# A change to a kernel

A Trainium2 kernel in Tile for eight cores. Each change is traced through the code before it is run; then its result is given, and at the end why.

## The inputs

From the reference program:

~~~python
D_MODEL = 2048
BATCH = 1
SEQ = 512
DEPTH = 1
HEAD_DIM = 64
ATT_WIDTH = 1024
RWKV_WIDTH = 1024
MIX_WIDTH = ATT_WIDTH + RWKV_WIDTH
N_ATT_HEADS = ATT_WIDTH // HEAD_DIM
N_RWKV_HEADS = RWKV_WIDTH // HEAD_DIM
DIL_PATTERNS = ((128, 1), (512, 4), (2048, 16))
ATT_BLOCK = 128
ROPE_THETA = 10000.0
DECAY_LORA = 64
AAA_LORA = 64
GATE_LORA = 160
NORM_EPS = 1e-5
LNX_EPS = 64e-5
SHIFT_WIDTH = 3 * RWKV_WIDTH + DECAY_LORA + AAA_LORA + GATE_LORA
IN_WIDTH = 4 * ATT_WIDTH + SHIFT_WIDTH + RWKV_WIDTH
kernel_name = 'hymba_rwkv7_dilated_attention_hybrid'
_first_inputs = setup_float32
_narrow_inputs = setup_float32
~~~

The reference program's inputs, by name, type and shape, before any split over the cores:

~~~text
x: bfloat16 [1, 512, 2048]
norm_g: bfloat16 [1, 2048]
w_in: bfloat16 [1, 2048, 8480]
shift_mu: bfloat16 [1, 3360]
w0: bfloat16 [1, 1024]
w2: bfloat16 [1, 64, 1024]
a0: bfloat16 [1, 1024]
a2: bfloat16 [1, 64, 1024]
g2: bfloat16 [1, 160, 1024]
k_k: bfloat16 [1, 1024]
k_a: bfloat16 [1, 1024]
r_k: bfloat16 [1, 16, 64]
lnx_g: bfloat16 [1, 1024]
lnx_b: bfloat16 [1, 1024]
w_out: bfloat16 [1, 2048, 2048]
final_g: bfloat16 [2048]
~~~

## The kernel

This version passes the check below.

~~~python
import math
import ml_dtypes
import numpy as np
import concourse.bass as bass
from concourse import mybir
BF = mybir.dt.bfloat16
F32 = mybir.dt.float32
AF = mybir.ActivationFunctionType
ALU = mybir.AluOpType
AX = mybir.AxisListType
G8 = [list(range(8))]
EIGHT = ("core_a", "core_b", "hbm")
C = 64
NCH = 8
KAPPA = 0.5 * math.exp(-0.5)
def input_shard_spec():
    return {
        "w0": (None, EIGHT),
        "w2": (None, None, EIGHT),
        "a0": (None, EIGHT),
        "a2": (None, None, EIGHT),
        "g2": (None, None, EIGHT),
        "k_k": (None, EIGHT),
        "k_a": (None, EIGHT),
        "r_k": (None, EIGHT, None),
        "lnx_g": (None, EIGHT),
        "lnx_b": (None, EIGHT),
    }
def _bf_consts():
    p = np.arange(128)
    h, s = p // 64, p % 64
    parts = {}
    parts["stack"] = (s[:, None] == np.arange(64)[None, :]).astype(np.float32)
    rot = np.zeros((128, 128), np.float32)
    for m in range(128):
        if m % 64 < 32:
            rot[m + 32, m] = -1.0
        else:
            rot[m - 32, m] = 1.0
    parts["rotk"] = rot
    same = (h[:, None] == h[None, :]).astype(np.float32)
    parts["cstack"] = parts["stack"] - 1.0 / 64
    t = s
    ma = -1.0 * same * (s[:, None] < t[None, :])
    mr = same * (s[:, None] <= t[None, :])
    parts["maskar"] = np.concatenate([ma, mr], axis=1)
    for lv in range(1, 7):
        b, hb = 2**lv, 2 ** (lv - 1)
        parts[f"lm{lv}"] = (
            same
            * ((s[:, None] // b) == (t[None, :] // b))
            * ((s[:, None] // hb) % 2 == 0)
            * ((t[None, :] // hb) % 2 == 1)
        )
    rel = p[:, None] + 384 - np.arange(512)[None, :]
    n = (
        ((rel >= 0) & (rel <= 128)).astype(np.float32)
        + ((rel >= 0) & (rel % 4 == 0))
        + ((rel >= 0) & (rel % 16 == 0))
    )
    parts["abias"] = np.where(n > 0, np.log(np.maximum(n, 1.0)) / 0.625, -1e30)
    return parts
def _f32_consts():
    p = np.arange(128)
    parts = {}
    inv = 10000.0 ** (-np.arange(0, 64, 2, dtype=np.float32) / 64.0)
    ang = np.arange(512, dtype=np.float32)[None, :] * inv[p % 32][:, None]
    parts["cos"] = np.cos(ang)
    parts["sin"] = np.sin(ang)
    return parts
def _pack(parts, dt):
    off, o = {}, 0
    for k, v in parts.items():
        off[k] = (o, v.shape[1])
        o += v.shape[1]
    return np.concatenate([np.asarray(v, np.float32) for v in parts.values()], axis=1).astype(dt), off
def kernel(tc, ins, outs):
    nc = tc.nc
    x = ins["x"][0]
    W = ins["w_in"][0]
    WO = ins["w_out"][0]
    out = outs[0][0]
    cb_np, cbo = _pack(_bf_consts(), ml_dtypes.bfloat16)
    cf_np, cfo = _pack(_f32_consts(), np.float32)
    idf_d = nc.inline_tensor(np.eye(128).astype(np.float32), name="idfconst")
    pair_np = (np.arange(128)[:, None] // 2 == np.arange(128)[None, :] // 2).astype(np.float32)
    pair_d = nc.inline_tensor(pair_np, name="pairconst")
    mk_d = nc.inline_tensor(np.repeat((np.arange(8) > 0).astype(np.float32)[:, None], 128, axis=1), name="mkconst")
    id_d = nc.inline_tensor(np.eye(128).astype(ml_dtypes.bfloat16), name="idconst")
    cb_d = nc.inline_tensor(cb_np, name="cbconst")
    cf_d = nc.inline_tensor(cf_np, name="cfconst")
    from contextlib import ExitStack
    with ExitStack() as es:
        P = es.enter_context(tc.sbuf_pool(name="main", bufs=1))
        P2 = es.enter_context(tc.sbuf_pool(name="rot2", bufs=2))
        P4 = es.enter_context(tc.sbuf_pool(name="rot4", bufs=4))
        P3 = es.enter_context(tc.sbuf_pool(name="rot3", bufs=3))
        PWT = es.enter_context(tc.sbuf_pool(name="wts", bufs=3))
        PW = es.enter_context(tc.psum_pool(name="pwork", bufs=3))
        PA = es.enter_context(tc.psum_pool(name="patt", bufs=2))
        PP = es.enter_context(tc.psum_pool(name="pproj", bufs=2))
        PO = es.enter_context(tc.psum_pool(name="py", bufs=1))
        def wk(shape=(128, 512), dt=F32):
            return PW.tile(list(shape), dt, name="wk", tag="wk")
        def wa(shape=(128, 512), dt=F32):
            return PA.tile(list(shape), dt, name="wa", tag="wa")
        pid = nc.sync.partition_id()
        cb = P.tile([128, cb_np.shape[1]], BF, name="cb")
        cf = P.tile([128, cf_np.shape[1]], F32, name="cf")
        def cB(k):
            o, n = cbo[k]
            return cb[:, o : o + n]
        def cF(k):
            o, n = cfo[k]
            return cf[:, o : o + n]
        identt = P.tile([128, 128], BF, name="identt")
        ident = identt[:]
        xo = P.tile([128, 1024], BF, name="xo", tag="T1")
        xp = P.tile([16, 128], BF, name="xp")
        mk = P.tile([128, 1], F32, name="mk")
        pairs = P.tile([128, 128], F32, name="pairs")
        nc.sync.dma_start(out=xo[:], in_=x[bass.ds(pid * 64, 64), :].rearrange("t (h c) -> (t h) c", h=2))
        eps = P.tile([128, 1], F32, name="eps")
        nc.vector.memset(eps[:], 1e-5)
        ones16 = P.tile([16, 128], F32, name="ones16")
        nc.vector.memset(ones16[:], 1.0)
        rr = P.tile([128, 2], F32, name="rr")
        nc.scalar.activation(out=rr[:, 0:1], in_=eps[:], func=AF.Sqrt)
        nc.sync.dma_start(out=xp[:], in_=x[bass.ds((pid * 64 + 511) % 512, 1), :].rearrange("o (k p) -> (o k) p", p=128))
        nc.scalar.dma_start(out=ident, in_=id_d[:, :])
        nc.scalar.dma_start(out=pairs[:], in_=pair_d[:, :])
        identf = P.tile([128, 128], F32, name="identf")
        gnrow = P.tile([16, 128], BF, name="gnrow")
        vrow = P.tile([16, 128], BF, name="vrow")
        nc.scalar.dma_start(out=gnrow[:], in_=ins["norm_g"][0].rearrange("(k p) -> k p", p=128))
        nc.scalar.dma_start(out=identf[:], in_=idf_d[:, :])
        mu = ins["shift_mu"][0]
        MU_R, MU_K, MU_V, MU_L, W0_, A0_, KK_, KA_, RK_, LG_, LB_ = 0, 1, 2, 3, 6, 7, 8, 9, 10, 11, 12
        nc.sync.dma_start(
            out=vrow[0:3, :], in_=mu[0:3072].rearrange("(a n) -> a n", a=3)[:, bass.ds(pid * 128, 128)])
        nc.gpsimd.dma_start(out=vrow[3:5, :], in_=mu[3072:3328].rearrange("(a n) -> a n", a=2))
        nc.gpsimd.dma_start(out=vrow[5:6, :], in_=mu[3232:3360].rearrange("(a n) -> a n", a=1))
        for i, k_ in ((KK_, "k_k"), (W0_, "w0"), (A0_, "a0"), (KA_, "k_a"), (LG_, "lnx_g"), (LB_, "lnx_b")):
            nc.gpsimd.dma_start(out=vrow[i : i + 1, :], in_=ins[k_][:, :])
        nc.gpsimd.dma_start(out=vrow[RK_ : RK_ + 1, :], in_=ins["r_k"].rearrange("o h c -> o (h c)"))
        xrt = P.tile([128, 8 * 512 + 32], F32, name="xr")
        xres = P.tile([128, 4, 256], BF, name="xres")
        def load_w(base, n, nm, dyn=True, parts=2, after=None):
            t = PWT.tile([128, 16, n], BF, name=nm, tag="w") if dyn else P.tile([128, 16, n], BF, name=nm, tag="L")
            if after is not None:
                nc.vector.tensor_copy(out=t[0:1, 0:16:8, 0:1], in_=after)
            src = (W[:, bass.ds(pid * n + base, n)] if dyn else W[:, base : base + n]).rearrange("(k p) n -> p k n", p=128)
            st = 16 // parts
            for i in range(parts):
                nc.sync.dma_start(out=t[:, i * st : i * st + st, :], in_=src[:, i * st : i * st + st, :])
            return t
        U0 = 4096
        w_lora = load_w(U0 + 3072, 288, "w_lora", dyn=False, parts=2)
        nc.sync.dma_start(out=mk[:], in_=mk_d[bass.ds(pid, 1), :].rearrange("o p -> p o"))
        w_u_k = PWT.tile([128, 16, 128], BF, name="w_uk", tag="w")
        uk_src = W[:, bass.ds(pid * 128 + U0 + 1024, 128)].rearrange("(k p) n -> p k n", p=128)
        def load_uk(a):
            for h in range(2):
                q = 8 * h + 4 * a
                nc.sync.dma_start(out=w_u_k[:, q : q + 4, :], in_=uk_src[:, q : q + 4, :])
        load_uk(0)
        w2p = P.tile([128, 128], BF, name="w2p")
        a2p = P.tile([128, 128], BF, name="a2p")
        g2a = P.tile([128, 128], BF, name="g2a")
        g2b = P.tile([128, 128], BF, name="g2b")
        nc.gpsimd.memset(w2p[:], 0.0)
        nc.gpsimd.memset(a2p[:], 0.0)
        nc.gpsimd.memset(g2b[:], 0.0)
        nc.sync.dma_start(out=w2p[0:64, :], in_=ins["w2"][0])
        nc.sync.dma_start(out=a2p[64:128, :], in_=ins["a2"][0])
        ps_gn = wk((128, 16))
        nc.tensor.matmul(ps_gn[:], lhsT=gnrow[:], rhs=ident[0:16, 0:16], start=True, stop=True)
        gf = P.tile([128, 16], F32, name="gf")
        nc.vector.tensor_copy(out=gf[:], in_=ps_gn[:])
        mhalf = P.tile([128, 8], F32, name="mhalf")
        nc.gpsimd.memset(mhalf[:], -0.5)
        ones_f = P.tile([128, 512], BF, name="ones_f")
        nc.gpsimd.memset(ones_f[:], 1.0)
        AR = P.tile([128, NCH, 3, 128], BF, name="AR")
        Bbd = P.tile([128, NCH, 128], BF, name="Bbd")
        Kbd = P.tile([128, NCH, 128], BF, name="Kbd")
        Vbd = P.tile([128, NCH, 128], BF, name="Vbd")
        Ybd = P.tile([128, NCH, 128], BF, name="Ybd")
        kz = P.tile([128, 2, 512], BF, name="kz")
        for tt_ in (AR, Bbd, Kbd, Vbd, Ybd, kz):
            nc.vector.memset(tt_[:], 0.0)
        nc.gpsimd.tensor_copy(out=AR[:, :, 2, :], in_=ident.unsqueeze(1).to_broadcast([128, NCH, 128]))
        front = es.enter_context(ExitStack())
        front.enter_context(tc.manual_schedule(engines={mybir.EngineType.PE, mybir.EngineType.Pool, mybir.EngineType.DVE, mybir.EngineType.Activation}))
        st = P.tile([128, 513], F32, name="st")
        nc.gpsimd.memset(st[:, 0:1], 0.0)
        hsel = P.tile([128, 2], BF, name="hsel")
        nc.gpsimd.memset(hsel[:], 0.0)
        nc.gpsimd.memset(hsel[0:64, 0:1], 1.0)
        nc.gpsimd.memset(hsel[64:128, 1:2], 1.0)
        brk = P.tile([128, 128], BF, name="brk")
        nc.gpsimd.memset(brk[:], 0.0)
        nc.gpsimd.memset(brk[0:64, 0:64], 1.0)
        nc.gpsimd.memset(brk[64:128, 64:128], 1.0)
        sxj = P.tile([128, 1024], BF, name="sxj", tag="T3")
        ssx = P.tile([128, 1], F32, name="ssx")
        spx = P.tile([16, 1], F32, name="spx")
        spj = P.tile([16, 128], BF, name="spj")
        nc.scalar.activation(out=sxj[:], in_=xo[:], func=AF.Square, accum_out=ssx[:])
        nc.scalar.activation(out=spj[:], in_=xp[:], func=AF.Square, accum_out=spx[:])
        ps_s = wk((128, 2))
        nc.tensor.matmul(ps_s[:, 0:1], lhsT=pairs[:], rhs=ssx[:], start=True, stop=True)
        nc.tensor.matmul(ps_s[:, 1:2], lhsT=ones16[:], rhs=spx[:], start=True, stop=True)
        nc.scalar.activation(out=rr[:], in_=ps_s[:], func=AF.Sqrt, scale=1.0 / 2048, bias=eps[:])
        nc.vector.reciprocal(out=rr[:], in_=rr[:])
        tanhw = P.tile([16, 1], F32, name="tanhw")
        nc.scalar.activation(out=tanhw[:], in_=spx[:], func=AF.Tanh)
        ps_p = PP.tile([128, 16], F32, name="psp", tag="proj")
        nc.tensor.matmul(ps_p[:], lhsT=xp[:], rhs=ident[0:16, 0:16], start=True, stop=True)
        xs = P.tile([128, 1024], BF, name="xs", tag="T2")
        ht = P.tile([128, 16, 64], BF, name="ht")
        hl = P.tile([128, 16, 65], BF, name="hl")
        xT = P.tile([128, 4, 8, 4, 64], BF, name="xT")
        lg = P.tile([128, 8, 3, 64], BF, name="lg")
        mga = P.tile([128, 2, 8, 256], BF, name="mga")
        mgr = P.tile([128, 2, 8, 256], BF, name="mgr")
        cc = es.enter_context(tc.collective(replica_groups=G8, shared_outs=[xT[:], lg[:], mga[:], mgr[:], xrt[:]], sems=13))
        free_sems = list(cc.sems)
        def gather(dst, src):
            rv = free_sems.pop(0)
            inc = cc.remote_dma_broadcast_einops(dst, src, remote_sem=rv, repeat="R p f -> S p R f")
            cc.wait_inc(rv, inc, acquire=[dst])
        ps_t = []
        for a in range(2):
            nc.vector.tensor_scalar(out=xs[:, a * 512 : a * 512 + 512], in0=xo[:, a * 512 : a * 512 + 512], scalar1=rr[:, 0:1], scalar2=None, op0=ALU.mult)
            ps_t.append(wk((128, 4, 128), BF))
            for j in range(4):
                nc.tensor.transpose(out=ps_t[a][:, j, :], in_=xs[:, a * 512 + j * 128 : a * 512 + j * 128 + 128], identity=ident)
        for a in range(2):
            for h in range(2):
                q = 2 * h + a
                nc.vector.tensor_tensor(
                    out=ht[:, 4 * q : 4 * q + 4, :], in0=ps_t[a][:].rearrange("p k (t h) -> p k t h", h=2)[:, :, :, h],
                    in1=gf[:, 4 * q : 4 * q + 4].unsqueeze(2).to_broadcast([128, 4, 64]), op=ALU.mult)
                gather(xT[:, q].rearrange("p r k t -> p r (k t)"), ht[:, 4 * q : 4 * q + 4, :].rearrange("p k t -> p (k t)"))
            if a == 0:
                nc.vector.tensor_copy(out=w_u_k[0:1, 4:13:8, 0:1], in_=ht[0:1, 0:16:8, 0:1])
                load_uk(1)
        nc.vector.tensor_tensor(out=rr[:, 1:2], in0=rr[:, 1:2], in1=mk[:], op=ALU.mult)
        nc.vector.scalar_tensor_tensor(out=hl[:, :, 0], in0=ps_p[:], scalar=rr[:, 1:2], in1=gf[:], op0=ALU.mult, op1=ALU.mult)
        nc.vector.tensor_copy(out=hl[:, :, 1:65], in_=ht[:])
        lo = P.tile([128, 3, 64], BF, name="lo")
        psl = PP.tile([128, 3, 65], F32, name="psl", tag="proj")
        lt = P.tile([128, 3, 64], F32, name="lt")
        for b, c0 in ((0, 0), (1, 128), (2, 160)):
            for k in range(16):
                nc.tensor.matmul(psl[:, b, :], lhsT=w_lora[:, k, c0 : c0 + 128], rhs=hl[:, k, :], start=(k == 0), stop=(k == 15))
        ps_v = wk((128, 16))
        nc.tensor.matmul(ps_v[:, 0:13], lhsT=vrow[0:13, :], rhs=ident[0:13, 0:13], start=True, stop=True)
        vf = P.tile([128, 16], F32, name="vf")
        nc.scalar.activation(out=vf[:, 0:13], in_=ps_v[:, 0:13], func=AF.Copy)
        vd = P.tile([128, 16], F32, name="vd")
        nc.gpsimd.tensor_scalar(out=vd[:, 0:6], in0=vf[:, 0:6], scalar1=-1.0, scalar2=1.0, op0=ALU.mult, op1=ALU.add)
        nc.gpsimd.tensor_scalar(out=vd[:, 6:10], in0=vf[:, 6:10], scalar1=0.5, scalar2=None, op0=ALU.mult)
        nc.gpsimd.tensor_scalar(out=vd[:, 15:16], in0=vf[:, KA_ : KA_ + 1], scalar1=-0.5, scalar2=1.0, op0=ALU.mult, op1=ALU.add)
        nc.gpsimd.tensor_scalar(out=brk[:], in0=brk[:], scalar1=vf[:, RK_ : RK_ + 1], scalar2=None, op0=ALU.mult)
        def bc3(t):
            return t[:, MU_L : MU_L + 3].unsqueeze(2).to_broadcast([128, 3, 64])
        lt2 = P.tile([128, 3, 64], F32, name="lt2")
        nc.vector.tensor_tensor(out=lt[:], in0=psl[:, :, 1:65], in1=bc3(vd), op=ALU.mult)
        nc.vector.tensor_tensor(out=lt2[:], in0=psl[:, :, 0:64], in1=bc3(vf), op=ALU.mult)
        nc.vector.tensor_tensor(out=lt[:], in0=lt[:], in1=lt2[:], op=ALU.add)
        nc.scalar.activation(out=lt2[:, 1:3, :], in_=lt[:, 1:3, :], func=AF.Tanh, scale=0.5)
        nc.scalar.activation(out=lo[0:64, 0, :], in_=lt[0:64, 0, :], func=AF.Tanh)
        nc.vector.tensor_copy(out=lo[64:128, 0, :], in_=lt[64:128, 0, :])
        nc.vector.tensor_scalar(out=lo[:, 1:3, :], in0=lt2[:, 1:3, :], scalar1=0.5, scalar2=0.5, op0=ALU.mult, op1=ALU.add)
        gather(lg[:].rearrange("p r a b -> p r (a b)"), lo[:].rearrange("p a b -> p (a b)"))
        w_u_r = load_w(U0, 128, "w_ur", after=lo[0:1, 1:3, 0:1])
        w_q = load_w(0, 128, "w_q")
        nc.sync.dma_start(out=g2a[:], in_=ins["g2"][0][0:128, :])
        nc.vector.tensor_copy(out=cb[0:1, 0:1], in_=lo[0:1, 2, 0:1])
        nc.sync.dma_start(out=cb[:], in_=cb_d[:, :])
        nc.sync.dma_start(out=g2b[96:128, :], in_=ins["g2"][0][128:160, :])
        nc.vector.tensor_copy(out=cf[0:1, 0:1], in_=lo[0:1, 2, 0:1])
        nc.sync.dma_start(out=cf[:], in_=cf_d[:, :])
        w_ka = load_w(1024, 128, "w_ka")
        w_u_v = load_w(U0 + 2048, 128, "w_uv")
        w_zr = load_w(U0 + 3360, 128, "w_zr")
        w_za = load_w(3072, 128, "w_za")
        w_va = load_w(2048, 128, "w_va")
        wo = P.tile([128, 16, 256], BF, name="wo")
        nc.sync.dma_start(out=xres[:], in_=x[:, bass.ds(pid * 256, 256)].rearrange("(i p) c -> p i c", p=128))
        nc.sync.dma_start(out=wo[:], in_=WO[:, bass.ds(pid * 256, 256)].rearrange("(k p) n -> p k n", p=128))
        fg = P.tile([128, 256], BF, name="fg")
        nc.sync.dma_start(out=fg[:], in_=ins["final_g"][bass.ds(pid * 256, 256)].partition_broadcast(128))
        def spread(src, m, dst_ps):
            rex = P2.tile([128, 512], F32, name="rex", tag="f32")
            nc.vector.tensor_copy(out=rex[:].rearrange("p (a b) -> p a b", b=512 // m), in_=src.unsqueeze(2).to_broadcast([128, m, 512 // m]))
            for t in range(4):
                nc.tensor.matmul(dst_ps[:, t * 128 : (t + 1) * 128], lhsT=rex[:, t * 128 : (t + 1) * 128], rhs=identf[:], start=True, stop=True)
        ks_all = [0, 1, 2, 3, 8, 9, 10, 11, 4, 5, 6, 7, 12, 13, 14, 15]
        def proj_part(ps, w, ks):
            for k in ks:
                nc.tensor.matmul(ps[:], lhsT=w[:, k, :], rhs=xT[:, k // 4, :, k % 4, :], start=(k == 0), stop=(k == 15))
        def proj(w, ks=range(16)):
            ps = PP.tile([128, 512], F32, name="proj", tag="proj")
            proj_part(ps, w, ks)
            return ps
        fillers = []
        done = [0.0]
        def fill(ns):
            done[0] += ns
            while done[0] > 0 and fillers:
                cost, fn = fillers.pop(0)
                fn()
                done[0] -= cost
        def proj_fill(w, after, bank=None):
            box = []
            def part(q):
                if q == 0:
                    box.append((bank or PP).tile([128, 512], F32, name="proj", tag="psY" if bank else "proj"))
                proj_part(box[0], w, range(4 * q, 4 * q + 4))
                if q == 3:
                    after(box[0])
            for q in range(4):
                fillers.append((1050, lambda q=q: part(q)))
        def shifted(ps, i, nm, o=None):
            t1 = P2.tile([128, 512], F32, name="t1", tag="f32")
            o = P.tile([128, 512], BF, name=nm) if o is None else o
            nc.scalar.activation(out=t1[:], in_=ps[:], func=AF.Copy, scale=vd[:, i : i + 1])
            nc.gpsimd.tensor_copy(out=o[:, 0:1], in_=t1[:, 0:1])
            nc.vector.scalar_tensor_tensor(
                out=o[:, 1:512], in0=ps[:, 0:511], scalar=vf[:, i : i + 1], in1=t1[:, 1:512], op0=ALU.mult, op1=ALU.add)
            return o
        ps_k = proj(w_u_k, ks_all)
        k0 = shifted(ps_k, MU_K, "k0")
        def lor(b):
            return lg[:, :, b, :]
        ps_w = wk()
        nc.tensor.matmul(ps_w[:], lhsT=w2p[:], rhs=lor(0), start=True, stop=True)
        ps_a = wk()
        nc.tensor.matmul(ps_a[:], lhsT=a2p[:], rhs=lor(0), start=True, stop=True)
        warm = wa()
        for k in range(4):
            nc.tensor.matmul(warm[:], lhsT=w_u_k[:, k, :], rhs=xT[:, 0, :, k, :], start=True, stop=True)
        thw = P2.tile([128, 512], F32, name="thw", tag="f32")
        nc.scalar.activation(out=thw[:], in_=ps_w[:], func=AF.Tanh, scale=0.5, bias=vd[:, W0_ : W0_ + 1])
        tha = P.tile([128, 512], BF, name="tha")
        nc.scalar.activation(out=tha[:], in_=ps_a[:], func=AF.Tanh, scale=0.5, bias=vd[:, A0_ : A0_ + 1])
        sq = P4.tile([128, 512], BF, name="sq", tag="b4")
        nc.scalar.activation(out=sq[:], in_=k0[:], func=AF.Square, scale=vf[:, KK_ : KK_ + 1])
        ps_ss = wk((128, 4, 2))
        for t in range(4):
            nc.tensor.matmul(ps_ss[:, t, :], lhsT=sq[:, t * 128 : (t + 1) * 128], rhs=hsel[:], start=True, stop=True)
        nc.vector.tensor_tensor_scan(out=st[:, 1:513], data0=ones_f[:], data1=thw[:], initial=0.0, op0=ALU.add, op1=ALU.add)
        rin = P.tile([128, 8], F32, name="rin")
        nc.vector.tensor_scalar(out=rin[:], in0=ps_ss[:].rearrange("p a b -> p (a b)"), scalar1=1e-24, scalar2=None, op0=ALU.max)
        nc.gpsimd.tensor_tensor(out=rin[:], in0=rin[:], in1=mhalf[:], op=ALU.pow)
        mid = st[:, 0:512].rearrange("p (c t) -> p c t", c=NCH)[:, :, 32:33]
        dd = P.tile([128, NCH, C + 1], F32, name="dd", tag="A")
        for i, j in ((0, 64), (64, 65)):
            nc.vector.tensor_tensor(
                out=dd[:, :, i:j], in0=st[:, i : i + 512].rearrange("p (c t) -> p c t", c=NCH)[:, :, 0 : j - i] if i == 0 else
                st[:, 1:513].rearrange("p (c t) -> p c t", c=NCH)[:, :, 63:64],
                in1=mid.to_broadcast([128, NCH, j - i]), op=ALU.subtract)
        def as_c(t):
            return t[:].rearrange("p (c t) -> p c t", c=NCH)
        Ea = P.tile([128, 512], BF, name="Ea")
        Er = P.tile([128, 512], BF, name="Er")
        Ek = P.tile([128, 512], BF, name="Ek")
        nc.scalar.activation(out=as_c(Ek), in_=dd[:, :, 1:65], func=AF.Exp, scale=KAPPA)
        nc.scalar.activation(out=as_c(Ea), in_=dd[:, :, 0:64], func=AF.Exp, scale=-KAPPA)
        nc.scalar.activation(out=as_c(Er), in_=dd[:, :, 1:65], func=AF.Exp, scale=-KAPPA)
        fd = P.tile([128, 7], F32, name="fd")
        ff = P.tile([128, 7], F32, name="ff")
        nc.vector.tensor_tensor(out=fd[:], in0=mid[:, 1:8, 0], in1=mid[:, 0:7, 0], op=ALU.subtract)
        nc.scalar.activation(out=ff[:], in_=fd[:], func=AF.Exp, scale=-KAPPA)
        ps_r = PP.tile([128, 512], F32, name="proj", tag="proj")
        proj_part(ps_r, w_u_r, range(16))
        ps_rb = wk()
        spread(rin[:], 8, ps_rb)
        km = P4.tile([128, 512], BF, name="km", tag="b4")
        nc.vector.tensor_scalar(out=km[:], in0=tha[:], scalar1=vd[:, KA_ : KA_ + 1], scalar2=vd[:, 15:16], op0=ALU.mult, op1=ALU.add)
        k1 = P.tile([128, 512], BF, name="k1")
        nc.vector.tensor_tensor(out=k1[:], in0=k0[:], in1=km[:], op=ALU.mult)
        av = P4.tile([128, 512], BF, name="av", tag="b4")
        nc.vector.tensor_scalar(out=av[:], in0=tha[:], scalar1=0.5, scalar2=0.5, op0=ALU.mult, op1=ALU.add)
        def bdmul(dst, a, b):
            for h in range(2):
                s_ = slice(h * 64, h * 64 + 64)
                nc.vector.tensor_tensor(
                    out=dst(h), in0=a[s_, :].rearrange("p (c t) -> p c t", c=NCH),
                    in1=b[s_, :].rearrange("p (c t) -> p c t", c=NCH), op=ALU.mult)
        bdmul(lambda h: Kbd[h * 64 : h * 64 + 64, :, h * 64 : h * 64 + 64], k1, Ek)
        r0 = shifted(ps_r, MU_R, "r0")
        bdmul(lambda h: AR[h * 64 : h * 64 + 64, :, 1, h * 64 : h * 64 + 64], r0, Er)
        kkn = P4.tile([128, 512], BF, name="kkn", tag="b4")
        nc.vector.scalar_tensor_tensor(out=kkn[:], in0=k0[:], scalar=vf[:, KK_ : KK_ + 1], in1=ps_rb[:], op0=ALU.mult, op1=ALU.mult)
        bv_ = P4.tile([128, 512], BF, name="bv_", tag="b4")
        nc.vector.tensor_tensor(out=bv_[:], in0=kkn[:], in1=av[:], op=ALU.mult)
        bdmul(lambda h: Bbd[h * 64 : h * 64 + 64, :, h * 64 : h * 64 + 64], bv_, Ek)
        bdmul(lambda h: AR[h * 64 : h * 64 + 64, :, 0, h * 64 : h * 64 + 64], kkn, Ea)
        ps_q = proj(w_q)
        front.close()
        mixr = P.tile([128, 512], BF, name="mixr")
        mixa = P.tile([128, 512], BF, name="mixa")
        def silu2(ps, nm):
            thz = P3.tile([128, 512], F32, name="thz", tag="f32a")
            nc.scalar.activation(out=thz[:], in_=ps[:], func=AF.Tanh, scale=0.5)
            zz = P.tile([128, 512], BF, name=nm)
            nc.vector.scalar_tensor_tensor(out=zz[:], in0=thz[:], scalar=1.0, in1=ps[:], op0=ALU.add, op1=ALU.mult)
            return zz
        gz = P.tile([128, 512], BF, name="gz")
        bo = P.tile([128, 512], BF, name="bo")
        box = {}
        def after_zr(ps):
            box["zz"] = silu2(ps, "zz")
        def gate():
            ps_g = wa()
            nc.tensor.matmul(ps_g[:], lhsT=g2a[:], rhs=lor(1), start=True, stop=False)
            nc.tensor.matmul(ps_g[:], lhsT=g2b[:], rhs=lor(2), start=False, stop=True)
            nc.vector.scalar_tensor_tensor(out=gz[:], in0=box["zz"][:], scalar=0.5, in1=ps_g[:], op0=ALU.mult, op1=ALU.mult)
        def bonus():
            ps_b = wa()
            nc.tensor.matmul(ps_b[:], lhsT=brk[:], rhs=rk[:], start=True, stop=True)
            nc.vector.tensor_tensor(out=bo[:], in0=ps_b[:], in1=v0[:], op=ALU.mult)
        srs = [None, None]
        def ynorm_q(g):
            ysq = P2.tile([128, 4, 64], F32, name="ysq")
            nc.scalar.activation(out=ysq[:], in_=psY[g], func=AF.Square)
            box["ysq", g] = ysq
            gs = slice(4 * g, 4 * g + 4)
            nc.scalar.activation(out=Ybd[0:64, gs, 0:64], in_=psY[g][0:64], func=AF.Copy)
            nc.scalar.activation(out=Ybd[64:128, gs, 64:128], in_=psY[g][64:128], func=AF.Copy)
        def ynorm_r(g):
            rsd = P2.tile([128, 4], F32, name="rsd")
            nc.vector.tensor_reduce(out=rsd[:], in_=box["ysq", g][:], axis=AX.X, op=ALU.add)
            nc.vector.tensor_scalar(out=rsd[:], in0=rsd[:], scalar1=1.0 / 64, scalar2=64e-5, op0=ALU.mult, op1=ALU.add)
            nc.gpsimd.tensor_tensor(out=rsd[:], in0=rsd[:], in1=mhalf[:, 0:4], op=ALU.pow)
            srs[g] = rsd
        def ynorm_s(g):
            rsd = srs[g]
            srs[g] = P2.tile([128, 4, 64], BF, name="sr")
            nc.vector.tensor_tensor(
                out=srs[g][:], in0=cB("stack").unsqueeze(1).to_broadcast([128, 4, 64]), in1=rsd[:].unsqueeze(2).to_broadcast([128, 4, 64]), op=ALU.mult)
        def ynorm_b(g):
            ps = wk((128, 4, 64))
            for j in range(4):
                nc.tensor.matmul(ps[:, j, :], lhsT=Ybd[:, 4 * g + j, :], rhs=srs[g][:, j, :], start=True, stop=True)
            tt_ = P2.tile([128, 256], BF, name="yt")
            sl = slice(256 * g, 256 * g + 256)
            nc.vector.scalar_tensor_tensor(
                out=tt_[:], in0=ps[:].rearrange("p a b -> p (a b)"), scalar=vf[:, LG_ : LG_ + 1], in1=bo[:, sl], op0=ALU.mult, op1=ALU.add)
            nc.vector.scalar_tensor_tensor(out=mixr[:, sl], in0=tt_[:], scalar=vf[:, LB_ : LB_ + 1], in1=gz[:, sl], op0=ALU.add, op1=ALU.mult)
            gather(mgr[:, g], mixr[:, sl])
        qT = P.tile([128, 512], BF, name="qT")
        va = [P.tile([128, 2, 128], BF, name=f"va{g}") for g in range(2)]
        def rope_a(ps, sc):
            raw = P2.tile([128, 512], BF, name="raw")
            nc.scalar.activation(out=raw[:], in_=ps[:], func=AF.Copy, scale=sc)
            box["raw"] = raw
        def rope_b(writes):
            raw = box["raw"]
            pr = wa()
            nc.tensor.matmul(pr[:], lhsT=cB("rotk"), rhs=raw[:], start=True, stop=True)
            m1 = P3.tile([128, 512], F32, name="m1", tag="f32a")
            nc.gpsimd.tensor_tensor(out=m1[:], in0=raw[:], in1=cF("cos"), op=ALU.mult)
            m2 = P3.tile([128, 512], F32, name="m2", tag="f32a")
            nc.vector.tensor_tensor(out=m2[:], in0=pr[:], in1=cF("sin"), op=ALU.mult)
            for dst, s_ in writes:
                (nc.gpsimd if len(writes) == 1 else nc.vector).tensor_tensor(out=dst, in0=m1[s_, :], in1=m2[s_, :], op=ALU.add)
        def vhalf(g, p):
            if p == 0:
                acc["v", g] = PP.tile([128, 256], F32, name="vacc", tag="proj")
            ps = acc["v", g]
            for k in (2 * p, 2 * p + 1):
                nc.tensor.matmul(ps[:], lhsT=w_va[:, k, :], rhs=xT[:, k // 4, 4 * g : 4 * g + 4, k % 4, :], start=(k == 0), stop=(k == 15))
            if p == 7:
                raw = P2.tile([128, 256], BF, name="vraw")
                nc.scalar.activation(out=raw[:], in_=ps[:], func=AF.Copy)
                box["raw", g] = raw
        def vtr(g):
            raw = box["raw", g]
            ps_va = wk((128, 2, 128), BF)
            for t in range(2):
                nc.tensor.transpose(out=ps_va[:, t, :], in_=raw[:, t * 128 : t * 128 + 128], identity=ident)
            nc.vector.tensor_copy(out=va[g][:], in_=ps_va[:])
        def after_za(ps):
            box["zza"] = silu2(ps, "zza")
        PT = []
        def qk(i, h):
            if not PT:
                PTT = P.tile([128, 2, 4, 512], BF, name="PTT", tag="L")
                PT.extend([PTT[:, 0], PTT[:, 1]])
            n = 128 * (i + 1)
            ps = wa()
            nc.tensor.matmul(ps[:, 0:n], lhsT=qT[:, i * 128 : (i + 1) * 128], rhs=kz[:, h, 0:n], start=True, stop=True)
            nm = P4.tile([128, 1], F32, name="nm")
            nc.vector.tensor_tensor_reduce(
                out=ps[:, 0:n], in0=ps[:, 0:n], in1=cB("abias")[:, 384 - 128 * i : 512], scale=-0.625, scalar=3e38,
                op0=ALU.add, op1=ALU.min, accum_out=nm[:])
            pn = P4.tile([128, 512], BF, name="pn")
            den = P4.tile([128, 1], F32, name="den")
            nc.scalar.activation(out=pn[:, 0:n], in_=ps[:, 0:n], func=AF.Exp, scale=-1.0, bias=nm[:], accum_out=den[:])
            box["qb", i, h] = pn, den
        def qb(i, h):
            pn, den = box["qb", i, h]
            rden = P4.tile([128, 1], F32, name="rden")
            nc.vector.reciprocal(out=rden[:], in_=den[:])
            dg = P4.tile([128, 128], BF, name="dg")
            nc.vector.tensor_scalar(out=dg[:], in0=ident, scalar1=rden[:], scalar2=None, op0=ALU.mult)
            box["at", i, h] = pn, dg
        def tr(i, h):
            n = 128 * (i + 1)
            pn, dg = box["at", i, h]
            ps2 = wa() if (i, h) in order[:3] else wk()
            for j in range(i + 1):
                nc.tensor.matmul(ps2[:, j * 128 : (j + 1) * 128], lhsT=pn[:, j * 128 : (j + 1) * 128], rhs=dg[:], start=True, stop=True)
            dst, src = PT[h][:, 0 : i + 1, i * 128 : (i + 1) * 128], ps2[:, 0:n].rearrange("p (j q) -> p j q", j=i + 1)
            nc.scalar.activation(out=dst, in_=src, func=AF.Copy)
        def pv_m(g):
            q0 = 256 * g
            ps_o = wk((128, 256))
            for h in range(2):
                for j in range(2 * g + 2):
                    c0 = max(q0, j * 128)
                    nc.tensor.matmul(
                        ps_o[h * 64 : h * 64 + 64, c0 - q0 : 256], lhsT=va[j // 2][:, j % 2, h * 64 : h * 64 + 64], rhs=PT[h][:, j, c0 : q0 + 256],
                        start=(j == 0), stop=(j == 2 * g + 1))
            box["po", g] = ps_o
        def pv_x(g):
            q0 = 256 * g
            ps_o = box["po", g]
            nc.vector.scalar_tensor_tensor(
                out=mixa[:, q0 : q0 + 256], in0=ps_o[:], scalar=0.5, in1=box["zza"][:, q0 : q0 + 256], op0=ALU.mult, op1=ALU.mult)
            gather(mga[:, g], mixa[:, q0 : q0 + 256])
        def out_r(t):
            g, i = t // 2, t % 2
            pso = box["pso", t] = (
                wk((128, 256)) if t == 3 else PO.tile([128, 256], F32, name="pso", tag="psY") if t == 1 else PP.tile([128, 256], F32, name="pso", tag="proj"))
            nc.tensor.matmul(pso[:], lhsT=ident, rhs=xres[:, t, :], start=True, stop=False)
            for R in range(8):
                nc.tensor.matmul(pso[:], lhsT=mgr[:, g, R, i * 128 : i * 128 + 128], rhs=wo[:, 8 + R, :], start=False, stop=False)
        def out_a(t):
            g, i = t // 2, t % 2
            pso = box["pso", t]
            for R in range(8):
                nc.tensor.matmul(pso[:], lhsT=mga[:, g, R, i * 128 : i * 128 + 128], rhs=wo[:, R, :], start=False, stop=(R == 7))
        def out_tile(t):
            g, i = t // 2, t % 2
            pso = box["pso", t]
            ob = P2.tile([128, 129], F32, name="ob")
            jk = P2.tile([128, 256], BF, name="jk")
            nc.scalar.activation(out=jk[:], in_=pso[:], func=AF.Square, accum_out=ob[:, 128:129])
            nc.vector.tensor_tensor(out=ob[:, 0:128].bitcast(BF), in0=pso[:], in1=fg[:], op=ALU.mult)
            og = xrt[:, t * 1032 : t * 1032 + 1032].rearrange("p (r f) -> p r f", r=8)
            gather(og, ob[:])
        def fin_r(t):
            og = xrt[:, t * 1032 : t * 1032 + 1032].rearrange("p (r f) -> p r f", r=8)
            rf = P2.tile([128, 1], F32, name="rf")
            nc.vector.tensor_reduce(out=rf[:], in_=og[:, :, 128:129].rearrange("p r j -> p j r"), axis=AX.X, op=ALU.add)
            nc.vector.tensor_scalar(out=rf[:], in0=rf[:], scalar1=1.0 / 2048, scalar2=1e-5, op0=ALU.mult, op1=ALU.add)
            nc.gpsimd.tensor_tensor(out=rf[:], in0=rf[:], in1=mhalf[:, 0:1], op=ALU.pow)
            box["rf", t] = rf
        def fin_s(t):
            og = xrt[:, t * 1032 : t * 1032 + 1032].rearrange("p (r f) -> p r f", r=8)
            rf = box["rf", t]
            oj = og[:, :, 0:128].bitcast(BF)
            nc.vector.tensor_scalar(out=oj, in0=oj, scalar1=rf[:], scalar2=None, op0=ALU.mult)
            nc.sync.dma_start(out=out[t * 128 : t * 128 + 128, :].rearrange("p (r c) -> p r c", r=8), in_=oj)
        v0 = P.tile([128, 512], BF, name="v0")
        def after_uv(ps):
            shifted(ps, MU_V, "v0", v0)
            for h in range(2):
                s_ = slice(h * 64, h * 64 + 64)
                nc.gpsimd.tensor_copy(out=Vbd[s_, :, h * 64 : h * 64 + 64], in_=v0[s_, :].rearrange("p (c t) -> p c t", c=NCH))
        gates = [(512, gate), (262, bonus)]
        rope_a(ps_q, 0.2)
        rope_b([(qT[:], slice(0, 128))])
        proj_fill(w_ka, lambda ps: rope_a(ps, 1.0))
        fillers.append((262, lambda: rope_b([(kz[0:64, 0, :], slice(0, 64)), (kz[64:128, 1, :], slice(64, 128))])))
        proj_fill(w_u_v, after_uv, PO)
        early, fillers = fillers, []
        proj_fill(w_zr, after_zr)
        zr_parts, fillers = fillers, []
        order = [(i, h) for i in (1, 0, 3, 2) for h in range(2)]
        att = []
        for u in range(len(order) + 2):
            if u < len(order):
                att.append((0, lambda u=u: (qk(*order[u]), qb(*order[u]))))
            if u >= 2:
                att.append((66 * (order[u - 2][0] + 1), lambda u=u: tr(*order[u - 2])))
        fillers = zr_parts
        za_box = []
        def za_part(q):
            if q == 0:
                za_box.append(PP.tile([128, 512], F32, name="proj", tag="proj"))
            proj_part(za_box[0], w_za, range(4 * q, 4 * q + 4))
        fillers.append((1050, lambda: za_part(0)))
        fillers.append((1050, lambda: za_part(1)))
        fillers.append((525, lambda: proj_part(za_box[0], w_za, range(8, 10))))
        LT = P.tile([128, NCH, 5, 128], BF, name="LT")
        identb = ident.unsqueeze(1).to_broadcast([128, 4, 128])
        maskb = cB("maskar").unsqueeze(1).to_broadcast([128, 2, 256])
        def chunk_mats(c2, src, o, act):
            ps = wk((128, 2, 256))
            for j in range(2):
                nc.tensor.matmul(ps[:, j, :], lhsT=src[:, c2 + j, :], rhs=AR[:, c2 + j, 0:2, :].rearrange("p a b -> p (a b)"), start=True, stop=True)
            if act:
                raw = P2.tile([128, 2, 256], BF, name="ltr")
                nc.scalar.activation(out=raw[:], in_=ps[:], func=AF.Copy)
                ps = raw
            nc.vector.tensor_tensor(out=LT[:, c2 : c2 + 2, o : o + 2, :].rearrange("p c a b -> p c (a b)"), in0=ps[:], in1=maskb, op=ALU.mult)
        def masked(lv, g, eng, nm):
            al = P2.tile([128, 4, 128], BF, name=nm)
            eng.tensor_tensor(out=al[:], in0=LT[:, 4 * g : 4 * g + 4, 0, :], in1=cB(f"lm{lv}").unsqueeze(1).to_broadcast([128, 4, 128]), op=ALU.mult)
            return al
        Al = {}
        T = [None, None]
        TT = [None, None]
        def inv_init(g):
            al = masked(1, g, nc.vector, f"Xp{g}")
            TT[g] = P2.tile([128, 4, 128], BF, name=f"TT{g}")
            nc.vector.tensor_tensor(out=TT[g][:], in0=al[:], in1=identb, op=ALU.add)
            Al[1, g] = masked(2, g, nc.vector if g == 0 else nc.gpsimd, f"al{g}")
            ps = wk((128, 4, 128))
            for j in range(4):
                nc.tensor.matmul(ps[:, j, :], lhsT=TT[g][:, j, :], rhs=ident, start=True, stop=True)
            T[g] = P2.tile([128, 4, 128], BF, name=f"T{g}")
            nc.scalar.activation(out=T[g][:], in_=ps[:], func=AF.Copy)
        Xs = [None, None]
        def inv_x(lv, g):
            ps = wk((128, 4, 128))
            for j in range(4):
                nc.tensor.matmul(ps[:, j, :], lhsT=Al[lv, g][:, j, :], rhs=T[g][:, j, :], start=True, stop=True)
            Xs[g] = P2.tile([128, 4, 128], BF, name=f"Xp{g}")
            nc.vector.tensor_tensor(out=Xs[g][:], in0=ps[:], in1=identb, op=ALU.add)
            if lv < 5:
                Al[lv + 1, g] = masked(lv + 2, g, nc.vector if g == 0 else nc.gpsimd, f"al{g}")
        def inv_t(lv, g):
            if lv < 5:
                ps3 = wk((128, 4, 128))
                for j in range(4):
                    nc.tensor.matmul(ps3[:, j, :], lhsT=TT[g][:, j, :], rhs=Xs[g][:, j, :], start=True, stop=True)
                Tn = P2.tile([128, 4, 128], BF, name=f"T{g}")
                nc.scalar.activation(out=Tn[:], in_=ps3[:], func=AF.Copy)
                T[g] = Tn
            ps2 = wk((128, 4, 128))
            for j in range(4):
                nc.tensor.matmul(ps2[:, j, :], lhsT=Xs[g][:, j, :], rhs=TT[g][:, j, :], start=True, stop=True)
            TTn = P2.tile([128, 4, 128], BF, name=f"TT{g}")
            (nc.scalar.activation(out=TTn[:], in_=ps2[:], func=AF.Copy) if g == 0 else nc.vector.tensor_copy(out=TTn[:], in_=ps2[:]))
            TT[g] = TTn
        Anat = P.tile([128, NCH, 128], BF, name="Anat", tag="T1")
        Knat = P.tile([128, NCH, 128], BF, name="Knat", tag="T2")
        def natural(src, dst, sc, g):
            ps = wk((128, 4, 128), BF)
            for j in range(4):
                nc.tensor.transpose(out=ps[:, j, :], in_=src(4 * g + j), identity=ident)
            nc.scalar.activation(out=dst, in_=ps[:], func=AF.Copy, scale=sc)
        def nat_a(g):
            natural(lambda c: AR[:, c, 0, :], Anat[:, 4 * g : 4 * g + 4], -1.0, g)
        def nat_b(g):
            natural(lambda c: Bbd[:, c, :], LT[:, 4 * g : 4 * g + 4, 4, :], 1.0, g)
        def nat_k(g):
            natural(lambda c: Kbd[:, c, :], Knat[:, 4 * g : 4 * g + 4], 1.0, g)
        chunk_mats(0, Bbd, 0, False)
        chunk_mats(2, Bbd, 0, True)
        nat_a(0)
        chunk_mats(4, Bbd, 0, False)
        chunk_mats(6, Bbd, 0, True)
        inv_init(0)
        nat_b(0)
        inv_init(1)
        Vs = P.tile([128, NCH, 64], BF, name="Vs")
        W1 = P.tile([128, NCH, 64], BF, name="W1")
        def next_early(lv):
            for _ in range(2):
                if early:
                    early.pop(0)[1]()
                elif fillers:
                    fillers.pop(0)[1]()
                    break
            if lv >= 3:
                for _ in range(2 if lv == 4 else 1):
                    att.pop(0)[1]()
        rk = P.tile([128, 512], BF, name="rk", tag="rk")
        nc.gpsimd.tensor_tensor(out=rk[:], in0=r0[:], in1=k1[:], op=ALU.mult)
        for lv in range(1, 6):
            inv_x(lv, 0)
            if lv == 1:
                chunk_mats(0, Kbd, 2, False)
            elif lv == 2:
                chunk_mats(4, Kbd, 2, False)
            elif lv == 4:
                nat_a(1)
            next_early(lv)
            inv_x(lv, 1)
            inv_t(lv, 0)
            if lv == 1:
                chunk_mats(2, Kbd, 2, False)
            elif lv == 2:
                chunk_mats(6, Kbd, 2, False)
            elif lv == 4:
                nat_k(0)
            elif lv == 5:
                ps = wk((128, NCH, 64))
                for c in range(NCH):
                    nc.tensor.matmul(ps[:, c, :], lhsT=Vbd[:, c, :], rhs=cB("cstack"), start=True, stop=True)
                nc.scalar.activation(out=Vs[:], in_=ps[:], func=AF.Copy)
            next_early(lv)
            if lv == 4:
                bonus()
            inv_t(lv, 1)
        while fillers:
            fillers.pop(0)[1]()
        def w1(_):
            ps = wk((128, NCH, 64))
            for c in range(NCH):
                nc.tensor.matmul(ps[:, c, :], lhsT=LT[:, c, 2, :], rhs=Vs[:, c, :], start=True, stop=True)
            nc.scalar.activation(out=W1[:], in_=ps[:], func=AF.Copy)
        U0s = P.tile([128, NCH, 64], BF, name="U0s")
        Pbd = P.tile([128, NCH, 128], BF, name="Pbd", tag="T3")
        MG = P.tile([128, NCH, 2, 128], BF, name="MG", tag="A")
        S = P.tile([128, NCH, 64], BF, name="S")
        psYt = PO.tile([128, 4, 64], F32, name="psY", tag="psY")
        psY = [psYt[:], None]
        def pu_p(g):
            gs = slice(4 * g, 4 * g + 4)
            ps = wk((128, 4, 128))
            for j in range(4):
                nc.tensor.matmul(ps[:, j, :], lhsT=TT[g][:, j, :], rhs=Anat[:, 4 * g + j, :], start=True, stop=True)
            (nc.scalar.activation(out=Pbd[:, gs], in_=ps[:], func=AF.Copy) if g == 0 else nc.vector.tensor_copy(out=Pbd[:, gs], in_=ps[:]))
        def pu_u(g):
            gs = slice(4 * g, 4 * g + 4)
            ps = wk((128, 4, 64))
            for j in range(4):
                nc.tensor.matmul(ps[:, j, :], lhsT=TT[g][:, j, :], rhs=W1[:, 4 * g + j, :], start=True, stop=True)
            nc.scalar.activation(out=U0s[:, gs], in_=ps[:], func=AF.Copy)
        def mg(c2):
            ps = wk((128, 2, 256))
            for j in range(2):
                nc.tensor.matmul(
                    ps[:, j, :].rearrange("p (a b) -> p a b", a=2), lhsT=Pbd[:, c2 + j, :], rhs=LT[:, c2 + j, 1:5:3, :],
                    start=(j == 0 or c2 % 4 == 0), stop=(c2 % 4 == 0))
            mo, ar = MG[:, c2 : c2 + 2].rearrange("p c a b -> p c (a b)"), AR[:, c2 : c2 + 2, 1:3, :].rearrange("p c a b -> p c (a b)")
            if c2 % 4 == 2:
                nc.tensor.matmul(ps[:], lhsT=ident, rhs=ar, start=False, stop=True)
                nc.scalar.activation(out=mo, in_=ps[:], func=AF.Copy)
            else:
                nc.vector.tensor_tensor(out=mo, in0=ps[:], in1=ar, op=ALU.add)
        def chain(c):
            psc = wk((128, 64))
            nc.tensor.matmul(psc[:], lhsT=LT[:, c, 4, :], rhs=U0s[:, c, :], start=True, stop=False)
            nc.tensor.matmul(psc[:], lhsT=Knat[:, c, :], rhs=Vs[:, c, :], start=False, stop=(c == 0))
            if c > 0:
                nc.tensor.matmul(psc[:], lhsT=MG[:, c, 1, :], rhs=S[:, c, :], start=False, stop=True)
            nc.vector.tensor_scalar(out=S[:, c + 1, :], in0=psc[:], scalar1=ff[:, c : c + 1], scalar2=None, op0=ALU.mult)
        def yout(c):
            py = psY[c // 4][:, c % 4, :]
            nc.tensor.matmul(py, lhsT=LT[:, c, 1, :], rhs=U0s[:, c, :], start=True, stop=False)
            nc.tensor.matmul(py, lhsT=LT[:, c, 3, :], rhs=Vs[:, c, :], start=False, stop=(c == 0))
            if c > 0:
                nc.tensor.matmul(py, lhsT=MG[:, c, 0, :], rhs=S[:, c, :], start=False, stop=True)
        acc = {}
        def z(p):
            proj_part(za_box[0], w_za, range(2 * p, 2 * p + 2))
        def zf(_):
            after_za(za_box[0])
        def va_(p):
            vhalf(0, p)
        def vb(p):
            vhalf(1, p)
        def qa(u):
            qk(*order[u])
        def qe(u):
            qb(*order[u])
        def t_(u):
            tr(*order[u])
        def chain_y(c):
            chain(c)
            yout(c)
        back = es.enter_context(ExitStack())
        back.enter_context(tc.manual_schedule(engines={mybir.EngineType.PE, mybir.EngineType.DVE, mybir.EngineType.Activation, mybir.EngineType.Pool}))
        def psy1(_):
            t = PP.tile([128, 4, 64], F32, name="psY1", tag="proj")
            psY[1] = t[:]
        G = lambda _: gate()
        B_ = lambda _: bonus()
        steps = [
            (pu_p, 0), (z, 5), (w1, 0), (pu_p, 1), (mg, 0), (z, 6), (pu_u, 0), (mg, 2), (chain, 0), (z, 7), (pu_u, 1), (chain, 1), (zf, 0), (yout, 0), (nat_b, 1), (t_, 3),
            (chain, 2), (yout, 1), (mg, 4), (nat_k, 1), (chain, 3), (yout, 2), (psy1, 0), (qa, 5), (va_, 0), (mg, 6), (chain, 4), (yout, 3),
            (ynorm_q, 0), (G, 0), (va_, 1), (va_, 2), (chain, 5), (yout, 4), (ynorm_r, 0), (qa, 6), (va_, 3), (va_, 4), (chain, 6), (qe, 5), (yout, 5), (va_, 5), (va_, 6), (va_, 7),
            (ynorm_s, 0), (yout, 6), (yout, 7), (ynorm_q, 1), (ynorm_r, 1), (vtr, 0), (ynorm_b, 0), (qe, 6), (t_, 4), (vb, 0), (vb, 1), (qa, 7), (pv_m, 0), (pv_x, 0), (ynorm_s, 1),
            (vb, 2), (vb, 3), (vb, 4), (ynorm_b, 1), (t_, 5), (vb, 5), (vb, 6), (vb, 7), (t_, 6), (qe, 7), (vtr, 1), (t_, 7), (out_r, 0), (pv_m, 1), (pv_x, 1), (out_a, 0), (out_tile, 0),
            (out_r, 1), (out_a, 1), (out_tile, 1), (out_r, 2), (out_a, 2), (fin_r, 0), (fin_s, 0), (out_tile, 2), (out_r, 3),
            (out_a, 3), (fin_r, 1), (out_tile, 3), (fin_s, 1), (fin_r, 2), (fin_s, 2), (fin_r, 3), (fin_s, 3),
        ]
        for fn, a in steps:
            fn(a)
~~~

## The check

Each version is built for the chip and then run in the instruction-level simulator with its race detector on. The run must end, and the outputs must be finite and agree with the reference within bounds. A version can fail by a data race, a semaphore race, a deadlock, NaN or inf, wrong values, a read of memory that it has not written, or a refusal by the build. The simulator fills memory that was never written with NaN and refuses most reads of bytes that still belong to an earlier tile. Tile gives a tile its slot at its first write; tiles of one tag take their slots in the order in which the code first writes them, while other ready work may be reordered; a deadlock over slots is found when the kernel is built.

## Change 1, to the kernel above

~~~diff
--- before.py
+++ after.py
@@ -598,7 +598,7 @@
             proj_part(za_box[0], w_za, range(4 * q, 4 * q + 4))
         fillers.append((1050, lambda: za_part(0)))
         fillers.append((1050, lambda: za_part(1)))
-        fillers.append((525, lambda: proj_part(za_box[0], w_za, range(8, 10))))
+        fillers.append((525, lambda: proj_part(za_box[0], w_za, range(8, 12))))
         LT = P.tile([128, NCH, 5, 128], BF, name="LT")
         identb = ident.unsqueeze(1).to_broadcast([128, 4, 128])
         maskb = cB("maskar").unsqueeze(1).to_broadcast([128, 2, 256])
@@ -765,8 +765,12 @@
         acc = {}
         def z(p):
             proj_part(za_box[0], w_za, range(2 * p, 2 * p + 2))
-        def zf(_):
-            after_za(za_box[0])
+        def zf_a(_):
+            box["thz"] = P3.tile([128, 512], F32, name="thz", tag="f32a")
+            nc.scalar.activation(out=box["thz"][:], in_=za_box[0][:], func=AF.Tanh, scale=0.5)
+        def zf_b(_):
+            box["zza"] = P.tile([128, 512], BF, name="zza")
+            nc.vector.scalar_tensor_tensor(out=box["zza"][:], in0=box["thz"][:], scalar=1.0, in1=za_box[0][:], op0=ALU.add, op1=ALU.mult)
         def va_(p):
             vhalf(0, p)
         def vb(p):
@@ -788,11 +792,11 @@
         G = lambda _: gate()
         B_ = lambda _: bonus()
         steps = [
-            (pu_p, 0), (z, 5), (w1, 0), (pu_p, 1), (mg, 0), (z, 6), (pu_u, 0), (mg, 2), (chain, 0), (z, 7), (pu_u, 1), (chain, 1), (zf, 0), (yout, 0), (nat_b, 1), (t_, 3),
-            (chain, 2), (yout, 1), (mg, 4), (nat_k, 1), (chain, 3), (yout, 2), (psy1, 0), (qa, 5), (va_, 0), (mg, 6), (chain, 4), (yout, 3),
-            (ynorm_q, 0), (G, 0), (va_, 1), (va_, 2), (chain, 5), (yout, 4), (ynorm_r, 0), (qa, 6), (va_, 3), (va_, 4), (chain, 6), (qe, 5), (yout, 5), (va_, 5), (va_, 6), (va_, 7),
+            (pu_p, 0), (z, 6), (w1, 0), (pu_p, 1), (mg, 0), (z, 7), (pu_u, 0), (zf_a, 0), (mg, 2), (chain, 0), (va_, 0), (pu_u, 1), (va_, 1), (chain, 1), (mg, 4), (zf_b, 0), (yout, 0),
+            (nat_b, 1), (t_, 3), (chain, 2), (yout, 1), (va_, 2), (nat_k, 1), (chain, 3), (yout, 2), (psy1, 0), (qa, 5), (mg, 6), (chain, 4), (yout, 3),
+            (ynorm_q, 0), (G, 0), (va_, 3), (chain, 5), (yout, 4), (ynorm_r, 0), (qa, 6), (va_, 4), (va_, 5), (chain, 6), (qe, 5), (yout, 5), (va_, 6), (va_, 7),
             (ynorm_s, 0), (yout, 6), (yout, 7), (ynorm_q, 1), (ynorm_r, 1), (vtr, 0), (ynorm_b, 0), (qe, 6), (t_, 4), (vb, 0), (vb, 1), (qa, 7), (pv_m, 0), (pv_x, 0), (ynorm_s, 1),
-            (vb, 2), (vb, 3), (vb, 4), (ynorm_b, 1), (t_, 5), (vb, 5), (vb, 6), (vb, 7), (t_, 6), (qe, 7), (vtr, 1), (t_, 7), (out_r, 0), (pv_m, 1), (pv_x, 1), (out_a, 0), (out_tile, 0),
+            (vb, 2), (vb, 3), (vb, 4), (qe, 7), (vb, 5), (vb, 6), (vb, 7), (t_, 5), (t_, 6), (vtr, 1), (ynorm_b, 1), (t_, 7), (out_r, 0), (pv_m, 1), (pv_x, 1), (out_a, 0), (out_tile, 0),
             (out_r, 1), (out_a, 1), (out_tile, 1), (out_r, 2), (out_a, 2), (fin_r, 0), (fin_s, 0), (out_tile, 2), (out_r, 3),
             (out_a, 3), (fin_r, 1), (out_tile, 3), (fin_s, 1), (fin_r, 2), (fin_s, 2), (fin_r, 3), (fin_s, 3),
         ]
~~~

### Trace

1. The diff, in order.
 - Filler: the last `za` filler covers `range(8, 12)` instead of `range(8, 10)`. It touches the `za` PSUM tile (pool `pproj`, tag `proj`), `w_za` and `xT`.
 - `zf` splits into `zf_a` (ACT Tanh into `thz`, tag `f32a`) and `zf_b` (DVE product into `zza`).
 - `steps`, first rows: `(z, 5)` is dropped; `zf_a`, `zf_b` and `va_` 0 to 2 move; `(mg, 4)` moves ahead of `(nat_b, 1)`; `va_` 3 to 7 are redistributed.
 - `steps`, later row: `qe 7` moves ahead of `t_ 5`, and `ynorm_b 1` goes behind `vtr 1`.

2. Does the `za` accumulation still cover k = 0 to 15 exactly once? `za_part(0)` and `za_part(1)` cover 0-3 and 4-7, and the filler covers 8-11. `z(6)` covers 12, 13 and `z(7)` covers 14, 15, with `range(2 * p, 2 * p + 2)`. `start=(k == 0)` falls in `za_part(0)` and `stop=(k == 15)` in `z(7)`. Leftover fillers are drained by `while fillers: fillers.pop(0)[1]()` before `steps`. The sum is complete before `zf_a`, which follows `z 7`.

3. Are the operands of `zf_a` and `zf_b` legal and written? ACT reads PSUM and writes fp32 in SBUF. DVE takes `thz` from SBUF and one PSUM input; the Trainium skill (PSUM page) allows at most one PSUM tensor input on VectorE, and there is one. `box["thz"]` is written in `zf_a` before `zf_b` reads it. `box["zza"]` is set in `zf_b`; its first reader is `pv_x 0`, several rows later. Tag `f32a` has 3 slots; the preceding tiles are m1, m2, m1, m2 and the `thz` of zr, all consumed by earlier code. Closed.

4. Do the two `proj` banks suffice now that `va_ 0` precedes `zf_b`? Order of first writes: w_ka, zr, za, vacc 0, psY1, vacc 1, pso 0.
 - vacc 0 takes zr's bank, whose readers in `after_zr` run in the fillers. At this time za holds the other bank.
 - psY1 is first written in `yout 4`, which needs za's bank; za's last reader, `zf_b`, comes earlier in `steps`, before `yout 0`.
 - vacc 1 (`vb 0`) needs vacc 0's bank, released by the ACT copy in `va_ 7`, earlier.
 - pso 0 needs psY1's bank, whose readers are in `ynorm_q 1`, also earlier.
 No instruction waits on a later one of its own queue, and each open group has a bank to itself, so no `first_mm` clears another's bits.

5. Are the `va_` trips complete? New order: 0, 1 before `chain 1`; 2 before `nat_k 1`; 3, 4, 5, 6, 7 later. Each p handles k = 2p, 2p+1, so 0 to 15 in order, ending with the `raw` copy. `vtr 0` comes after. `w_va` is the eighth tile of tag `w` with 3 slots, taking over from the fifth, `w_uv`, consumed in `early`; it does not depend on za ending.

6. Does the new place of `qe 7` overrun the 4-slot tags? The attention list has been popped 8 times during levels 3 to 5 (1+1, 2+2, 1+1): qk0, qk1, qk2, tr0, qk3, tr1, qk4, tr2. That leaves `t_ 3` and `qa 5` on. At `qe 7`, dg 4 is released by `t_ 4`, so dg 5, 6, 7 are live: three slots. `pn` 7 was written in `qa 7`, when pn 3 had been read by `t_ 3`. Closed.

7. Does `ynorm_b 1` still precede its consumers? Its `gather(mgr[:, 1], ...)` feeds `out_r 2`, two rows down. `srs[1]` comes from `ynorm_s 1`, which is earlier. It holds.

8. Are all operands of `mg(4)` written at its new place? It runs j = 0, 1 with `lhsT=Pbd[:, c2 + j, :], rhs=LT[:, c2 + j, 1:5:3, :]`, that is, chunks 4 and 5, planes 1 and 4 of LT.
 - `Pbd` chunks 4 to 7 come from `pu_p 1`, in the first row, earlier.
 - Plane 1 comes from `chunk_mats(4, Bbd, 0, False)`, which writes `LT[:, 4:6, 0:2]`. The Kbd calls write `o : o + 2` with o = 2, planes 2 and 3.
 - Plane 4 is written only by `nat_b(g)`: `LT[:, 4 * g : 4 * g + 4, 4, :]`. `nat_b(0)`, called after `inv_init(0)`, fills chunks 0 to 3. Chunks 4 to 7 need `nat_b(1)`.

9. Where is `nat_b(1)` called? Its only call is in `steps`. The new row reads `(chain, 1), (mg, 4), (zf_b, 0), (yout, 0),` and the next begins `(nat_b, 1), (t_, 3)`. Before the change `(nat_b, 1)` stood ahead of `(mg, 4)`. Could the schedule put the write first? `back` holds PE, DVE, ACT and Pool under `manual_schedule`, and a read traced before a write becomes a write-after-read dependence: `nat_b(1)`'s ACT copy waits for `mg(4)`, not the reverse. Could something else have filled the bytes? The initial memsets cover `(AR, Bbd, Kbd, Vbd, Ybd, kz)`, not LT, and LT has its own tag with bufs=1.

10. Consequence: PE streams `LT[:, 4, 4, :]` and `LT[:, 5, 4, :]`, 128 bf16 columns each, before any write. `mg 0` and `mg 2` read chunks 0 to 3 and are sound; `mg 6` follows `nat_b 1` and is sound too. The values would go on into `MG[:, 4, 1, :]` and `MG[:, 5, 1, :]`, used by `chain 4` and `chain 5`, so NaN would spread to the state if the read itself were let through.

11. Weighing: accumulation, banks, slots and the attention order close. The read of plane 4 for chunks 4 and 5 ahead of its only writer is certain on every schedule, since program order fixes it. It should be met as a read of never-written memory at `mg(4)`; NaN downstream is the second form of the same fault.

Verdict before the run: it reads memory that it has not written, or goes out of bounds (chance of passing: 2 in 100).

### Result

The version read memory that it had not written, or went out of bounds.

~~~text
concourse.bass_interp.WorkerFailure: Worker process crashed during simulation: 1 (exit code 1), 2 (exit code 1), 3 (exit code 1), 4 (exit code 1), 5 (exit code 1), 6 (exit code 1), 7 (exit code 1), 8 (exit code 1)
Worker 1 raised RuntimeError: Attempt to read data for sbuf tensor LT_505 (id: 96) accessed memory that's partially uninitialized
(The other workers' errors are in this exception's `raised`, and on stderr.)
~~~

## Trying a fix

Steps 8 to 10 of the trace already found this fault. The message's tensor `LT_505` is the tile `LT`, partially uninitialized because plane 4 of chunks 4 and 5 is read by `(mg, 4)` before `(nat_b, 1)`, its only writer. A repair has to put that writer ahead of `(mg, 4)`.

~~~diff
--- before.py
+++ after.py
@@ -793,6 +793,6 @@
         B_ = lambda _: bonus()
         steps = [
-            (pu_p, 0), (z, 6), (w1, 0), (pu_p, 1), (mg, 0), (z, 7), (pu_u, 0), (zf_a, 0), (mg, 2), (chain, 0), (va_, 0), (pu_u, 1), (va_, 1), (chain, 1), (mg, 4), (zf_b, 0), (yout, 0),
-            (nat_b, 1), (t_, 3), (chain, 2), (yout, 1), (va_, 2), (nat_k, 1), (chain, 3), (yout, 2), (psy1, 0), (qa, 5), (mg, 6), (chain, 4), (yout, 3),
+            (pu_p, 0), (z, 6), (w1, 0), (pu_p, 1), (mg, 0), (z, 7), (pu_u, 0), (zf_a, 0), (mg, 2), (chain, 0), (va_, 0), (pu_u, 1), (va_, 1), (chain, 1), (nat_b, 1), (mg, 4), (zf_b, 0), (yout, 0),
+            (t_, 3), (chain, 2), (yout, 1), (va_, 2), (nat_k, 1), (chain, 3), (yout, 2), (psy1, 0), (qa, 5), (mg, 6), (chain, 4), (yout, 3),
             (ynorm_q, 0), (G, 0), (va_, 3), (chain, 5), (yout, 4), (ynorm_r, 0), (qa, 6), (va_, 4), (va_, 5), (chain, 6), (qe, 5), (yout, 5), (va_, 6), (va_, 7),
             (ynorm_s, 0), (yout, 6), (yout, 7), (ynorm_q, 1), (ynorm_r, 1), (vtr, 0), (ynorm_b, 0), (qe, 6), (t_, 4), (vb, 0), (vb, 1), (qa, 7), (pv_m, 0), (pv_x, 0), (ynorm_s, 1),
~~~

With `(nat_b, 1)` directly ahead of `(mg, 4)`, the ACT copy fills plane 4 of chunks 4 to 7 before PE reads it, and `mg 6` stays behind it. `nat_b` takes one more `wk` slot earlier, but its copy releases it without waiting on later work. `Bbd` is complete since `front`. The remaining risk is a second fault hidden by the crash, in the `proj` banks or the moved attention steps; those orders close on recount. Chance of passing: 90 in 100.

The patched version passed the check.

The run confirms that the refused read is gone and that no second fault was hidden behind it in the simulator; the patched version was not run on a chip. The patch cures the fault. It moves only `(nat_b, 1)`, so every other move of the change stays. The added wait of `mg(4)` is the needed one. `nat_b(1)` now also stands ahead of `zf_b` and `yout(0)`.

## Why change 1 failed

The rule comes from the code and the checker: a dependence follows traced order, so a read traced first does not wait for the later write. In the original kernel the order of `steps` alone protected these lines, with `(nat_b, 1)` ahead of `(mg, 4)`.

A chip would be harmed (not run): the matmul would take whatever bytes lay there into `MG[:, 4, 1, :]` and `MG[:, 5, 1, :]`, which `chain` 4 and 5 multiply into the state.

The trace in hindsight. Steps 8 and 9 decided it, and they hold. Step 6 holds: `(qe, 5)`, `(qe, 6)` and `(t_, 4)` precede `(qe, 7)`, and `(t_, 5)` follows it, so dg 5, 6 and 7 are live in three slots. The attention pops in step 6 also recount to eight. Step 7 is false in one detail: `(out_r, 2)` stands in the next row, not two rows down; it still comes after `(ynorm_b, 1)`, so the conclusion holds. The result settles the doubt in step 11 between NaN and a refused read: the read was refused. The patched version, which keeps the `va_` and `qe 7` moves, also bears out the bank and slot reasoning of steps 4 to 6 in the simulator.

To carry over. When an emission list is reordered, check for each step whose order against a writer of its operands has changed that every plane and chunk it reads is still written earlier in the traced order, by an earlier entry or by code ahead of the list.
